# A change to a kernel

A Trainium2 kernel in raw Bass. Each change is traced through the code before it is run; then its result is given, and at the end why.

## The inputs

From the reference program:

~~~python
D_MODEL = 1024
BATCH = 1
SEQ = 1024
DEPTH = 1
D_MIX = D_MODEL
D_LRU = D_MIX // 2
LRU_BLOCKS = 8
LRU_BLOCK = D_LRU // LRU_BLOCKS
LRU_C = 8.0
CONV_W = 4
CONV_LEFT = 2
N_ATT_HEADS = 4
D_ATT = D_MIX - D_LRU
HEAD_DV = D_ATT // N_ATT_HEADS
HEAD_DK = HEAD_DV // 2
QK_W = N_ATT_HEADS * 2 * HEAD_DK
D_IN_PROJ = 2 * D_LRU + 2 * QK_W + D_ATT
SPLITS = [D_LRU, 2 * D_LRU, 2 * D_LRU + QK_W, 2 * D_LRU + 2 * QK_W]
N_BUCKETS = 32
MAX_DISTANCE = 128
Q_BLOCK = 128
N_EXPERTS = 16
EC_FACTOR = 2
D_FF_EXPERT = D_MODEL
EPS = 1e-6
D_PLE = 256
D_MIX_2 = 2 * D_MODEL
D_SSM = D_MIX_2 // 2
D_CONF = D_MIX_2 - D_SSM
SSM_HEAD_DIM = 64
SSM_HEADS = D_SSM // SSM_HEAD_DIM
SSM_GROUPS = 2
SSM_HPG = SSM_HEADS // SSM_GROUPS
SSM_STATE = 128
SSM_CONV_K = 4
CHUNK = 128
CONF_K = 31
LN_EPS = 1e-5
RMS_EPS = 1e-5
COLS = (D_SSM,
        D_SSM,
        SSM_GROUPS * SSM_STATE,
        SSM_GROUPS * SSM_STATE,
        SSM_HEADS,
        2 * D_CONF,
        D_CONF)
def setup_inputs(seed=0):
    out = dict(first_inputs(seed))
    for name, value in second_inputs(seed + 1).items():
        if name != "x":
            out[name + "_2"] = value
    return out
def setup_inputs(seed=0):
    import zlib
    import numpy as np
    out = dict(_drawn_inputs(seed))
    spreads = {}
    factors = {'lru_b_a': 2.707,
     'g_q': 8.0,
     'g_k': 8.0,
     'lambda_qk': 4.237,
     'g_attn_out': 6.791,
     'rel_bias': 4.001,
     'g_norm2': 3.363}
    for name, (base, spread) in spreads.items():
        noise = np.random.default_rng([zlib.crc32(name.encode()), seed]).standard_normal(out[name].shape)
        drawn = base * np.exp(spread * noise) if base else spread * noise
        out[name] = jnp.asarray(drawn.astype(out[name].dtype))
    for name, factor in factors.items():
        out[name] = (out[name] * factor).astype(out[name].dtype)
    return out
~~~

## The kernel

This version passes the check below. Parts that the changes do not touch are left out, as marked.

~~~python
import math
import numpy as np
import concourse.bass as bass
from concourse import mybir
from contextlib import ExitStack
F32 = mybir.dt.float32
F32R = mybir.dt.float32r
U32 = mybir.dt.uint32
ALU = mybir.AluOpType
ACT = mybir.ActivationFunctionType
AX = mybir.AxisListType
P = 128
D = 1024
S = 1024
KD = D // P
NT = S // P
# ... lines 17 to 23 left out
BIAS_W = (NT - 1) * P + S
LAM_INIT = 0.8 - 0.6 * math.exp(0.0)
E = 16
CAP = 2 * S // E
SH = 16
HPG = 8
# ... lines 30 to 33 left out
NU = 3
# ... lines 35 to 40 left out
def program(nc, A, one_hot, out):
# ... lines 42 to 44 left out
    tokens_acc = dram("tokens_acc", (S, D))
    ffn_in = dram("ffn_in", (S, D))
    h_emb = dram("h_emb", (S, D))
    spill = dram("spill", (28, P, S))
    cs_rows = dram("cs_rows", (P, P))
    ple_rows = dram("ple_rows", (S, D))
# ... lines 51 to 64 left out
    U_MOE = len(units)
# ... lines 66 to 74 left out
    start = {"cg": COL_GATE, "bc": COL_B, "xs": 0, "z": COL_Z}
    for name in IN2:
        kind, m = name[:-1], int(name[-1])
        units.append((COL_GLU + 256 * m, COL_GLU + 1024 + 256 * m) if kind == "glu"
                     else cols(w_in2, start[kind] + HALF * m))
    U_OUT2 = len(units)
    units += [cols(w_out2[D * k:D * k + D], HALF * n) for k in (1, 0) for n in range(2)]
# ... lines 82 to 85 left out
    with ctx:
# ... lines 87 to 89 left out
        def sem(name, kept=False):
            s = nc.alloc_semaphore(name=name)
            if not kept:
                first_block_sems.append(s)
            return s
        W_BASE = -(-nc.sbuf_base // 64) * 64
        W = sb("W", [P, NU, KD * HALF])
        ring = [W[:, s, :].rearrange("p (k n) -> p k n", k=KD) for s in range(NU)]
# ... lines 98 to 102 left out
        ident = sb("ident", [P, P])
# ... lines 104 to 110 left out
        Q = ctx.enter_context(nc.psum_tensor("Q", [P, 8, HALF], F32))
# ... lines 112 to 149 left out
        skip_col = small_cols(KD)
# ... lines 151 to 158 left out
        used_at = {}
# ... lines 160 to 184 left out
        def uses(first, products, per_unit, n_units):
            for i in range(n_units):
                used_at[first + i] = (products, per_unit * (i + 1))
        def send_units(sync, end):
            while sent[0] < min(end, U_END):
                u = sent[0]
                send_unit(sync, u)
                sent[0] += 1
        def send_unit(sync, u):
            s, was = home_of(u), [v for v in range(u) if home_of(v) == home_of(u)]
            if was:
                sync.wait_ge(*used_at[was[-1]])
            src = units[u]
            dst = moe_slot(s) if U_MOE <= u < U_IN2 else ring[s]
            if isinstance(src, tuple):
                for half, c0 in enumerate(src):
                    sync.dma_start(dst[:, :, 256 * half:256 * half + 256], cols(w_in2, c0, 256))\
                        .then_inc(w_ready[s], 16)
            else:
                sync.dma_start(dst, src).then_inc(w_ready[s], 16)
        def unit_level(u):
            return sum(32 if isinstance(units[v], tuple) else 16 for v in range(u + 1) if home_of(v) == home_of(u))
        def home_of(u):
            if U_MOE <= u < U_IN2:
                q = (u - U_MOE) % MOE_SLOTS
                return (U_MOE + q) % NU if q < NU else q
            if u < U_IN:
                return (0, 2)[u % 2]
            if u == U_GATE2 + 1:
                return (U_OUT + 1) % NU
            return (U_OUT2 + (u - U_OUT2) % 2) % NU if u >= U_OUT2 else u % NU
        def unit(pe, u):
            pe.wait_ge(w_ready[home_of(u)], unit_level(u))
            return ring[home_of(u)]
        def moe_slot(s):
            return W[:, s, :].rearrange("p (k n) -> p k n", k=4) if s < NU else tiles(26 + 4 * (s - NU), 4)
# ... lines 221 to 238 left out
        for i in range(6):
            used_at[U_GATE1 + i] = (mod_mm, 5 + i)
        for i in range(2):
            used_at[U_GATE2 + i] = (mod_mm, 11 + i)
# ... lines 243 to 261 left out
        def small_loads(queue):
            def col(dst, v):
                queue.dma_start(dst, v, allow_slow_non_contiguous=True).then_inc(small_in, 16)
                n_small.append(1)
# ... lines 266 to 281 left out
        x_lru = arena[:, 24 * 1024:24 * 1024 + NLRU * (S + TAPS - 1)].rearrange("p (m n) -> p m n", m=NLRU)
# ... lines 283 to 290 left out
        h1_high, h1_low = rounded("h1_high", 16, [P, KD, S]), rounded("h1_low", 0, [P, KD, S])
# ... lines 292 to 313 left out
        STEPS = 8
        readers = "v" * 4 + "sss" * STEPS + "s" * 4 + "v" * 8
        def feature_at(f):
            return f if f < 4 else 4 + 3 * (f - 4) if f < 4 + STEPS else 4 + 3 * STEPS + f - 4 - STEPS
        for i in range(4):
            used_at[U_IN + i] = (proj_mm, feature_at(4 * i + 3) + 1)
        used_at[U_V] = (proj_mm, 40)
# ... lines 321 to 324 left out
        with nc.Block() as block:
            @block.sync
            def _(sync):
# ... lines 328 to 340 left out
                send_units(sync, U_GATE1 + NU)
            @block.gpsimd
            def _(pool):
                g_link(nc.gpsimd.memset(ones[:], 1.0))
                g_link(nc.gpsimd.affine_select(out=ident[:], in_=ones[:], compare_op=ALU.is_equal, fill=0.0,
# ... lines 346 to 356 left out
            def _(pe):
                def turn_x(t):
# ... lines 359 to 361 left out
                    for k in range(KD):
                        ins = nc.tensor.transpose(Q[:, 2 * (t % 2) + k // 4, P * (k % 4):P * (k % 4) + P],
                                                  x_sb[:, t, P * k:P * k + P], ident[:])
# ... lines 365 to 377 left out
                def feature(f):
# ... lines 379 to 382 left out
                    for half in range(2):
                        at = slice(HALF * half, HALF * half + HALF)
# ... lines 385 to 388 left out
                def gates(j):
                    m, d = divmod(j, 2)
                    pe.wait_ge(xc_ready, m + 1)
                    for g in range(2):
                        n = 5 + 3 * j + g
                        pair_free(pe, n)
                        for half in range(2):
                            for q in range(2):
                                rows = slice(DK * q, DK * q + DK)
# ... lines 398 to 414 left out
                def early(f, k):
# ... lines 416 to 418 left out
                    for half in range(2):
                        at = slice(HALF * half, HALF * half + HALF)
# ... lines 421 to 426 left out
                nc.tensor.transpose(Q[:, 7, 0:4 * KD], row_stack, ident[0:4 * KD, 0:4 * KD]).then_inc(row_tr, 1)
# ... lines 428 to 462 left out
                for j in range(STEPS):
# ... lines 464 to 467 left out
                for f in range(4 + STEPS, FEATURES):
                    feature(f)
                for t in range(NT):
                    n = 32 + t
                    pair_free(pe, n)
                    for k in range(KD):
# ... lines 474 to 476 left out
                        at = slice(P * t, P * t + P)
# ... lines 478 to 481 left out
            def _(dve):
# ... lines 483 to 486 left out
                def add_rows(half):
                    at = slice(KD // 2 * half, KD // 2 * half + KD // 2)
# ... lines 489 to 506 left out
                def copy_x(m):
                    dve.wait_ge(proj_mm, m + 1)
                    nc.vector.tensor_copy(x_lru[:, m, LEFT:LEFT + S], bank2(m)).then_inc(proj_v, 1)
                def conv(m):
                    dve.wait_ge(proj_v, m + 1)
                    for j in range(TAPS):
                        w = conv_w[:, NLRU * j + m:NLRU * j + m + 1]
                        if j == 0:
                            ins = nc.vector.tensor_scalar(xc[:, m], x_lru[:, m, 0:S], w, conv_b[:, m:m + 1],
                                                          ALU.mult, ALU.add)
                        else:
                            ins = nc.vector.scalar_tensor_tensor(xc[:, m], x_lru[:, m, j:j + S], w, xc[:, m],
# ... lines 519 to 522 left out
                def recurrence(j):
# ... lines 524 to 537 left out
                    lru_level.append(counts["v"])
# ... lines 539 to 586 left out
                v_link(nc.vector.memset(x_lru[:, :, LEFT + S:], 0.0))
# ... lines 588 to 595 left out
                for j in range(STEPS):
# ... lines 597 to 608 left out
            def _(act):
# ... lines 610 to 630 left out
                def gates(j):
# ... lines 632 to 634 left out
                    for g, dst in enumerate((t_r, t_i)):
# ... lines 636 to 638 left out
                        nc.scalar.activation(dst, bank2(n % 4), ACT.Sigmoid, bias=lru_b[:, b0:b0 + 1])\
# ... lines 640 to 646 left out
                act.dma_start(row_stack[0:2 * KD], A["b_mod"][0, 0:2 * D].rearrange("(m p) -> m p", p=P)).then_inc(row_in, 16)
# ... lines 648 to 656 left out
                for t in range(NT):
# ... lines 658 to 662 left out
                    nc.scalar.activation(rstd[:, t:t + 1], ssq[:, t:t + 1], ACT.Sqrt, bias=eps_col, scale=1.0 / D)\
# ... lines 664 to 683 left out
                for j in range(STEPS):
# ... lines 685 to 689 left out
                evacuate(4 + STEPS)
                in_first(FEATURES - 1)
                for f in range(5 + STEPS, FEATURES):
                    evacuate(f)
                    if f == 5 + STEPS:
                        in_first(FEATURES)
                    in_first(FEATURES + f - 4 - STEPS)
# ... lines 697 to 706 left out
        QUARTER, REPEAT = S // 4, P // VECS
# ... lines 708 to 711 left out
        qk_parts = rounded("qk_parts", 3, [P, S])
# ... lines 713 to 719 left out
        y_high = [rounded(f"ylru_high{m}", t, [P, S]) for m, t in enumerate((6, 7, 8, 9))]
        y_low = rounded("ylru_low", 34, [P, NLRU, S])
# ... lines 722 to 736 left out
        with nc.Block() as block:
            @block.sync
            def _(sync):
                sync.dma_start(hot, one_hot).then_inc(hot_in, 16)
                for u in (4, 6, 8):
                    bias = A["b_mod"][0, HALF * u:HALF * u + D].rearrange("(o n) -> o n", o=1)
                    sync.dma_start(mod_rows[u][0:1], bias).then_inc(mod_in, 16)
                send_units(sync, U_OUT)
                sync.dma_start(mod_rows[10], bc_row(A["b_mod"][0, HALF * 10:HALF * 10 + D], D)).then_inc(late_bias_in, 16)
                send_units(sync, U_GATE2)
                sync.wait_ge(late_bias_in, 16)
            @block.gpsimd
            def _(pool):
                def choose(a, base, pattern, per_row):
# ... lines 751 to 753 left out
                    made.append(1)
# ... lines 755 to 770 left out
            def _(pe):
# ... lines 772 to 813 left out
                for b in range(HEADS):
                    ins = nc.tensor.transpose(Q[:, 7, P * b:P * b + P], qk_sum[:, b], ident[:])
# ... lines 816 to 842 left out
            def _(act):
# ... lines 844 to 872 left out
                nc.scalar.activation(tiles(5)[:, DK:P].rearrange("p (o e) -> p o e", e=VECS),
                                     ident[:].rearrange("p (o two e) -> p o two e", two=2, e=VECS)[:, :, 1],
# ... lines 875 to 910 left out
            def _(dve):
# ... lines 912 to 924 left out
                def low_rows(g):
# ... lines 926 to 931 left out
                    for q in range(4):
                        at = slice(32 * q, 32 * q + 32)
# ... lines 934 to 994 left out
        with nc.Block() as block:
            @block.tensor
            def _(pe):
                def scores(i):
                    h, t = divmod(i, NT)
                    for j in range(2):
                        if i:
                            pe.wait_ge(max_ready, 2 * (i - 1) + j + 1)
                        rows = slice(DK * j, DK * j + DK)
# ... lines 1004 to 1017 left out
                def turn_weights(i):
# ... lines 1019 to 1021 left out
                    for k in range(NT):
                        ins = nc.tensor.transpose(Q[:, 4 + k // 4, P * (k % 4):P * (k % 4) + P],
                                                  score[i % 3][0][:, P * k:P * k + P], ident[:])
# ... lines 1025 to 1034 left out
            def _(dve):
                def maxima(i):
                    h, t = divmod(i, NT)
                    bias = bias_all[:, h, P * (NT - 1 - t):P * (NT - 1 - t) + S]
# ... lines 1039 to 1102 left out
        att_high, att_low = rounded("att_high", 28, [P, HEADS, S]), rounded("att_low", 24, [P, HEADS, S])
# ... lines 1104 to 1133 left out
        p_sb = W[:, PLE_SLOT, 0:2 * D].rearrange("p (t q) -> p t q", t=NT)
        w_ple = W[:, PLE_SLOT, 2 * D:4 * D].rearrange("p (k n) -> p k n", k=2)
# ... lines 1136 to 1156 left out
        with nc.Block() as block:
            @block.sync
            def _(sync):
                sync.dma_start(gain2, bc_row(A["g_norm2"][0], D)).then_inc(gain2_in, 16)
# ... lines 1161 to 1173 left out
                send_units(sync, U_MOE)
# ... lines 1175 to 1181 left out
            def _(pe):
                def three(n, t, k):
                    bank, at = Q[:, (NT * n + t) % 4, :], slice(P * t, P * t + P)
# ... lines 1185 to 1198 left out
                def turn_heads(h):
# ... lines 1200 to 1202 left out
                    for t in range(NT):
                        ins = nc.tensor.transpose(Q[:, 4 + 2 * (h % 2) + t // 4, P * (t % 4):P * (t % 4) + P],
                                                  o_rows[:, h, t], ident[:])
                    ins.then_inc(att_tr, 1)
                def turn(t):
# ... lines 1208 to 1212 left out
                    for k in range(KD):
                        ins = nc.tensor.transpose(Q[:, 4 + k // 4, P * (k % 4):P * (k % 4) + P],
                                                  h2[t % 4][:, P * k:P * k + P], ident[:])
# ... lines 1216 to 1249 left out
                for j in range(2):
                    for t in range(NT):
                        ins = nc.tensor.transpose(Q[:, PLE_BANKS[2 * j + t // 4], P * (t % 4):P * (t % 4) + P],
                                                  p_sb[:, t, P * j:P * j + P], ident[:])
                ins.then_inc(p_tr, 1)
                pe.wait_ge(aff_ready, 1)
                for t in range(HT):
                    ins = nc.tensor.transpose(Q[0:PAIR, 4, P * t:P * t + P], aff_pair[:, t], ident[:])
# ... lines 1258 to 1272 left out
                nc.tensor.transpose(Q[:, 6, 0:E], best_v, ident[0:E, 0:E])
                nc.tensor.transpose(Q[:, 6, E:2 * E], best_f, ident[0:E, 0:E]).then_inc(top_tr, 1)
            @block.scalar
            def _(act):
# ... lines 1277 to 1287 left out
                for t in range(NT):
                    act.wait_ge(x2_ready, t + 1)
                    s_link(nc.scalar.activation(tiles(2), x2[:, t], ACT.Square, accum_out=ssq[:, t:t + 1]))
                    nc.scalar.activation(rstd[:, t:t + 1], ssq[:, t:t + 1], ACT.Sqrt, bias=eps_col, scale=1.0 / D)\
# ... lines 1292 to 1321 left out
            def _(pool):
# ... lines 1323 to 1330 left out
                for j in range(2):
                    pool.dma_start(skip_col[DK * j:DK * j + DK], skips[j].broadcast_to((DK, KD)),
# ... lines 1333 to 1338 left out
            def _(dve):
                def add_mix(n, t):
                    i = NT * n + t
                    dve.wait_ge(out_mm, i + 1)
                    half = slice(HALF * n, HALF * n + HALF)
# ... lines 1344 to 1424 left out
        w_high = [rounded(f"w_high{j}", f, [P, 2, D]) for j, f in enumerate((8, 10, 14, 16))]
        w_low = [rounded(f"w_low{j}", f, [P, 2, D]) for j, f in enumerate((18, 20, 22, 24))]
# ... lines 1427 to 1442 left out
        def weights_in(r, j):
# ... lines 1444 to 1446 left out
            return w_ready[home_of(U_MOE + q)], level
        def chunk_src(r, j):
            return moe_slot(home_of(U_MOE + place_of(r, j) // 2))[:, 2 * (j % 2):2 * (j % 2) + 2]
# ... lines 1450 to 1452 left out
        for u in range(UPE * E):
            used_at[U_MOE + u] = (moe_mm, 2 * u + 2)
# ... lines 1455 to 1468 left out
        hT_high, hT_low = rounded("hT_high", 16, [P, KD, S]), rounded("hT_low", 24, [P, KD, S])
# ... lines 1470 to 1489 left out
        folded = tiles(2)[:, 0:S // GROUPS]
# ... lines 1491 to 1513 left out
        vector_reads = [w for w in order if w[0] in ("value", "turn", "bc", "xs") or w[0] in ("mean", "var") and w[1]]
        chunks = [w for w in order if w[0] not in ("mean", "var", "turn")]
        act_list = []
        for i in range(len(chunks) + 4):
            if 0 <= i - 2 < len(chunks) and chunks[i - 2][0] in ("bc", "xs"):
                act_list.append(("first", chunks[i - 2]))
            if i < len(chunks):
                act_list.append(("high", i))
            for p in (i - 3, i - 2):
                if 0 <= p < len(chunks) and (chunks[p][0] in ("bc", "xs")) == (p == i - 3) and chunks[p][0] != "value":
                    act_list.append(("step", chunks[p]))
# ... lines 1525 to 1530 left out
        staged = [w for w in order if w[0] in ("cg", "xs", "z")]
        slot_of = {"cg": 0, "xs": 12, "z": 20}
        shorts = [w for w in order if w[0] in ("bc", "xs")]
# ... lines 1534 to 1540 left out
        FOLD = S // GROUPS
        conf_scaled, conf_act = sem("conf_scaled"), sem("conf_act")
        cg_in, cg_used = [sem(f"cg_in{j}") for j in range(4)], sem("cg_used")
        for i, name in enumerate(IN2):
            kind, m = name[:-1], int(name[-1])
            last = ("value", 2 * m + 1) if kind == "glu" else (kind, 4 * m + 3)
            used_at[U_IN2 + i] = (in2_mm, place[last] + 1)
# ... lines 1548 to 1559 left out
        STEPS = 2 * NT
        xs = tiles(24, KD)
        y_ssm = xs
        Y_BANKS, FROM_BANK, STATE_BANKS = (3, 4), 6, (5, 7)
        conf_high, conf_low = rounded("conf_high", 16, [P, KD, S]), rounded("conf_low", 8, [P, KD, S])
        conf_high_ready, conf_low_ready = sem("conf_high_ready"), sem("conf_low_ready")
        relu_ready = sem("relu_ready")
        spare, spare2 = (W[:, (U_OUT2 + j) % NU, :].rearrange("p (j n) -> p j n", j=4) for j in (2, 1))
        decayed = [spare2[:, 0], tiles(2), spare[:, 0]]
        conf_sq = [tiles(0), tiles(1), tiles(3), tiles(5), tiles(37)] + [spare2[:, j] for j in (0, 2, 3)]
        W2_Z6 = (32, 7)[chunks.index(("z", 6)) % 2]
        cs_bc = [spare2[:, 1], tiles(W2_Z6), spare[:, 1]]
        x_dt = [spare2[:, 2], tiles(4), spare[:, 2]]
        from_state = [spare[:, 3, HALF * j:HALF * j + HALF] for j in range(2)]
        state = tiles(3)
        xs_first = tiles(5).rearrange("p (k n) -> p k n", k=KD)
        turned = [spare2[:, 3, 2 * P:4 * P], tiles(37)[:, 0:2 * P]]
# ... lines 1577 to 1584 stand in the diff
        factor_ready, from_ready = sem("factor_ready"), sem("from_ready")
# ... lines 1586 to 1592 stand in the diff
            return cs_in[sums_place[i]], 16 * sums_place[:i + 1].count(sums_place[i])
        def send_sums(sync, i):
            rows = cs_rows[HPG * i:HPG * i + HPG].rearrange("(o h) n -> o (h n)", o=1)
            sync.dma_start(sums_of(i), rows.broadcast_to((P, HPG * P))).then_inc(sums_in(i)[0], 16)
        def segment_cols(j, i):
            c, g = divmod(i, 2)
            return keep[:, P * j + SH * c + HPG * g:P * j + SH * c + HPG * g + HPG]
        AHEAD = 2
        def pair_of(n):
            return (n + 2) % 4
        def product2(pe, n, i, k, halves):
            if chunks[i][0] == "dt":
                high, low, rows = w2_high[i % 2][:, :, 0:SH], w2_high[i % 2][:, :, SH:2 * SH], slice(0, SH)
            else:
                u, c0 = chunk_of(chunks[i])
                high, low, rows = w2_high[i % 2][:], ring_low[:, u % NU, :, c0:c0 + P], slice(0, P)
            for w, x in ((high, hT_high), (high, hT_low), (low, hT_high)):
# ... lines 1610 to 1627 left out
        with nc.Block() as block:
            @block.sync
            def _(sync):
                for u in range(MOE_SLOTS, UPE * E):
# ... lines 1632 to 1635 left out
                    s = home_of(U_MOE + u)
# ... lines 1637 to 1639 left out
                sync.dma_start(emb_g, bc_row(A["ln_emb_g_2"], D)).then_inc(vec_in, 16)
                send_units(sync, U_IN2 + NU - 1)
                sync.wait_ge(h_tr, E)
                sync.wait_ge(y_added, 16 * (E - 1))
                for t in range(NT):
                    if t == PICKED:
                        sync.wait_ge(*low_level(E, 1))
                        sync.dma_start(emb_b, bc_row(A["ln_emb_b_2"], D)).then_inc(vec_in, 16)
# ... lines 1648 to 1650 left out
                send_units(sync, U_IN2 + NU)
# ... lines 1652 to 1656 left out
            def _(pe):
                def turn_xe():
                    for k in range(KD):
                        ins = nc.tensor.transpose(Q[:, 6 + k // 4, P * (k % 4):P * (k % 4) + P],
                                                  xe[:, P * k:P * k + P], ident[:])
                    ins.then_inc(xe_tr, 1)
                def turn_h():
                    for k in range(KD):
                        ins = nc.tensor.transpose(Q[:, 6 + k // 4, P * (k % 4):P * (k % 4) + P],
                                                  h_e[:, P * k:P * k + P], ident[:])
# ... lines 1667 to 1717 left out
                def turn_vecs():
                    pe.wait_ge(small2_in, 16 * (4 + NT + 8))
                    for m in range(12):
                        bank, c0 = 5 + 2 * (m // 6), VROWS * (m % 6)
                        ins = nc.tensor.transpose(Q[:, bank, c0:c0 + VROWS], stack[:, P * m:P * m + P],
                                                  ident[0:VROWS, 0:VROWS])
# ... lines 1724 to 1726 left out
                for t in range(PICKED):
                    pe.wait_ge(xt_in[t], 16)
                    for n in range(2):
                        nc.tensor.matmul(Q[:, 4 + 2 * t + n, :], ident[:], xt[t][:, HALF * n:HALF * n + HALF],
# ... lines 1731 to 1737 left out
                for t in range(NT):
# ... lines 1739 to 1741 left out
                    for k in range(KD):
                        ins = nc.tensor.transpose(Q[:, 2 * (t % 2) + k // 4, P * (k % 4):P * (k % 4) + P],
                                                  xt[t][:, P * k:P * k + P], ident[:])
# ... lines 1745 to 1755 left out
            def _(act):
# ... lines 1757 to 1760 left out
                def rounded_turn(dst):
                    return nc.scalar.activation(dst[:], bank2(3).rearrange("p (k n) -> p k n", k=KD), ACT.Copy)
# ... lines 1763 to 1829 left out
            def _(dve):
                def low_part(t):
                    dve.wait_ge(emb_T, t + 1)
                    cols_t = slice(P * t, P * t + P)
# ... lines 1834 to 1849 left out
                def low_turn(dst, high):
                    return nc.vector.tensor_tensor(dst[:], bank2(3).rearrange("p (k n) -> p k n", k=KD),
# ... lines 1852 to 1858 left out
                def hidden(r, first=False):
# ... lines 1860 to 1863 left out
                    for n in range(2):
                        half = slice(HALF * n, HALF * n + HALF)
# ... lines 1866 to 1969 left out
                    pool.wait_ge(emb_gained, t + 1)
                    nc.gpsimd.tensor_tensor(xt[t], xt[t], emb_b, ALU.add).then_inc(emb_ready, 1)
                pool.wait_ge(vec_in, 32)
                shifted_rows(0)
                nc.gpsimd.memset(stack, 0.0).then_inc(vecs_zero, 1)
                shifted_rows(1)
                pool.wait_ge(vecs_zero, 1)
                rows = [(0, A["conf_conv_w_2"][0]), (31, A["conf_conv_b_2"]), (32, A["ssm_conv_w_2"][0]),
                        (36, A["ssm_conv_b_2"]), (37, A["conf_ln_g_2"]), (38, A["conf_ln_b_2"]),
                        (39, A["ssm_norm_g_2"]), (40, A["b_glu_2"][0].rearrange("(h n) -> h n", h=2))]
                for i, (r0, v) in enumerate(rows):
                    pool.dma_start(stack[r0:r0 + v.shape[0], 0:v.shape[1]], v).then_inc(small2_in, 16)
                    if i in (3, 7):
                        shifted_rows(2 + i // 4)
                for t in range(4, NT - 1):
                    shifted_rows(t)
        nc.clear_and_free_semaphores(middle_sems)
# ... lines 1987 to 1999 stand in the diff
                        sync.wait_ge(relu_ready, free[-1])
                        sync.wait_ge(factor_ready, free[-1])
                    send_sums(sync, i)
# ... lines 2003 to 2021 stand in the diff
                for j in range(2):
                    pool.wait_ge(stage_out[j], 16 * (KD // 2))
                for k in range(KD):
                    if k >= 4:
                        pool.wait_ge(cg_used, k - 3)
                    pool.dma_start(cg_sb[k % 4], spill[k]).then_inc(cg_in[k % 4], 16)
                for i in range(STEPS):
                    c, g = divmod(i, 2)
                    by_head = decayed[i % 3].rearrange("p (h n) -> p h n", h=HPG)
                    over_heads = cb[c % 2][:, g].rearrange("p (o n) -> p o n", o=1).broadcast_to((P, HPG, P))
                    pool.wait_ge(cb_ready, c + 1)
                    pool.wait_ge(decay_ready, i + 1)
                    nc.gpsimd.tensor_tensor(by_head, by_head, over_heads, ALU.mult).then_inc(m_ready, 1)
            @block.tensor
            def _(pe):
                def spread(n):
                    for g in range(GROUPS):
                        c0 = FOLD * (g % 2)
                        ins = nc.tensor.matmul(Q[:, 2 * pair_of(n) + g // 2, c0:c0 + FOLD],
                                               ident[:, 32 * g:32 * g + 1].broadcast_to((P, P)), folded,
                                               start=True, stop=True)
                    return ins
                def chunk(c):
                    cols_c = slice(P * c, P * c + P)
                    if c:
                        pe.wait_ge(xw_ready, 2 * c)
                        pe.wait_ge(turned_ready, c)
                        pe.wait_ge(cb_ready, c)
# ... lines 2050 to 2060 stand in the diff
                        ins = nc.tensor.matmul(Q[:, 2, 2 * P + P * g:3 * P + P * g], bc_conv[:, g, cols_c],
                                               bc_conv[:, 2 + g, cols_c], start=True, stop=True)
                    ins.then_inc(chunk_mm, 1)
                def carried(i):
                    c, g = divmod(i, 2)
                    pe.wait_ge(state_ready, i - 1)
                    if i >= 3:
                        pe.wait_ge(from_ready, i - 2)
                    nc.tensor.matmul(Q[:, FROM_BANK, :], bc_conv[:, 2 + g, P * c:P * c + P],
                                     state[:, HALF * g:HALF * g + HALF], start=True, stop=True).then_inc(from_mm, 1)
                def outputs(i):
                    c, g = divmod(i, 2)
                    pe.wait_ge(xw_ready, i + 1)
                    if i < 2:
                        pe.wait_ge(in2_s, s_level["z", 6 + i])
                    if c < NT - 1:
                        pe.wait_ge(turned_ready, c + 1)
                        if i >= 2:
# ... lines 2079 to 2084 left out
                    if i >= 2:
                        pe.wait_ge(y_out, i - 1)
                    bank = Y_BANKS[i % 2]
                    for m in range(HPG // 2):
                        cols_m = slice(P * m, P * m + P)
                        if c:
                            nc.tensor.matmul(Q[:, bank, cols_m], from_state[i % 2][:, cols_m], ident[:],
# ... lines 2092 to 2098 left out
                for n, (kind, m) in enumerate(order):
# ... lines 2100 to 2105 left out
                    if kind == "turn":
                        pe.wait_ge(scan_ready, 1)
                        for j, src in enumerate((dt_f, cs_f, w_f)):
                            ins = nc.tensor.transpose(Q[:, 2 * pair_of(n), P * j:P * j + P], src, ident[:])
# ... lines 2110 to 2136 left out
                for i in range(STEPS):
                    if i % 2 and i + 1 < STEPS:
                        chunk(i // 2 + 1)
                    outputs(i)
                    if 2 <= i + 1 < STEPS:
                        carried(i + 1)
            @block.scalar
            def _(act):
                def pair(what):
                    n = place[what]
                    act.wait_ge(in2_mm, n + 1)
                    return bank2(pair_of(n))
                def squares():
                    for k in range(KD):
                        act.wait_ge(centred, k + 1)
                        nc.scalar.activation(conf_sq[k], conf[:, k], ACT.Square).then_inc(sq_ready2, 1)
                def conf_silu(k):
                    act.wait_ge(conf_scaled, k + 1)
                    nc.scalar.activation(conf[:, k], conf[:, k], ACT.Silu, bias=vecs[:, k, 38:39],
                                         scale=vecs[:, k, 37:38]).then_inc(conf_act, 1)
                def decays(i):
                    act.wait_ge(*sums_in(i))
                    if i >= 3:
                        act.wait_ge(y_mm, i - 2)
                    cs_col = segment_cols(1, i)
                    for h in range(HPG):
# ... lines 2163 to 2168 stand in the diff
                                         ACT.Exp).then_inc(factor_ready, 1)
                    act.wait_ge(relu_ready, i + 1)
                    nc.scalar.activation(decayed[i % 3], decayed[i % 3], ACT.Exp, scale=-1.0).then_inc(decay_ready, 1)
                def read_turned(c):
                    act.wait_ge(chunk_mm, c + 1)
                    if c >= 2:
                        act.wait_ge(st_mm, 2 * (c - 1))
                    nc.scalar.activation(turned[c % 2], Q[:, 2, 0:256], ACT.Copy).then_inc(turned_ready, 1)
                def conf_high_part(t):
                    cols_t = slice(P * t, P * t + P)
                    nc.scalar.activation(conf_high[:, :, cols_t], conf[:, :, cols_t], ACT.Copy)\
                        .then_inc(conf_high_ready, 1)
                def scan_begin():
                    nc.scalar.activation(grown, keep[:, P:2 * P], ACT.Exp).then_inc(grown_ready, 1)
                    read_turned(0)
                    decays(0)
                    decays(1)
                nc.scalar.activation(dt_cols[:, 1:2], dt_cols[:, 1:2], ACT.Exp).then_inc(rate_ready, 1)
                for todo, what in act_list:
# ... lines 2188 to 2200 left out
                    if todo == "first":
                        src, dst, col = pair(what), short_dst(what), m if kind == "xs" else KD + m
                        if kind == "xs":
                            i = staged.index(what)
                            act.wait_ge(stage_out[i % 2], 16 * (i // 2))
                        nc.scalar.activation(dst, src, ACT.Identity, bias=vecs[:, col, 36:37], scale=vecs[:, col, 35:36])\
# ... lines 2207 to 2227 left out
                    elif kind == "xs":
                        act.wait_ge(in2_v, v_level[what])
                        i = staged.index(what)
                        ins = nc.scalar.activation(stage[i % 2], stage[i % 2], ACT.Silu)
                    elif kind in ("mean", "var") and m == 0:
                        func, bias, scale = (ACT.Copy, 0.0, 1.0) if kind == "mean" else (ACT.Sqrt, eps5_col, 1.0 / D)
                        ins = nc.scalar.activation(folded, pair(what)[:, 0:FOLD], func, bias=bias, scale=scale)
                    elif kind == "dt":
                        ins = nc.scalar.activation(dt_x, pair(what)[0:SH], ACT.Identity, bias=dt_cols[0:SH, 0:1])
                    ins.then_inc(in2_s, 1)
                    if kind == "dt":
                        act.wait_ge(in2_s, s_level[what])
                        for c in range(NT):
                            act.dma_start(dt_f[SH * c:SH * c + SH], dt_x[:, P * c:P * c + P]).then_inc(dt_folded, 16)
                    if what in staged:
                        act.wait_ge(in2_s, s_level[what])
                        act.dma_start(spill[slot_of[kind] + m], stage[i % 2]).then_inc(stage_out[i % 2], 16)
                    if what == ("mean", 0):
                        squares()
                for i in range(2, STEPS):
                    c, g = divmod(i, 2)
# ... lines 2249 to 2255 stand in the diff
                    if g:
                        conf_high_part(c)
                act.wait_ge(stage_out[0], 16 * (len(staged) // 2))
            @block.vector
            def _(dve):
                def long_tap(i, j):
                    w, u = vecs[:, i, CONF_K - 1 - j:CONF_K - j], u_sb[:, i % U_HELD]
                    if j == 0:
                        ins = nc.vector.tensor_scalar(conf[:, i], u, w, vecs[:, i, 31:32], ALU.mult, ALU.add)
                    else:
                        ins = nc.vector.scalar_tensor_tensor(conf[:, i, j:], u[:, 0:S - j], w, conf[:, i, j:],
                                                             ALU.mult, ALU.add)
                    if j == CONF_K - 1:
                        ins.then_inc(conf_ready, 1)
                        dve.wait_ge(conf_ready, i + 1)
                    else:
                        v_link(ins)
# ... lines 2273 to 2279 left out
                def short_conv(what):
                    n, i = place[what], shorts.index(what)
                    kind, m = what
                    col = m if kind == "xs" else KD + m
                    dve.wait_ge(first_tap, i + 1)
                    raw, dst = bank2(pair_of(n)), short_dst(what)
                    for j in range(1, 4):
                        ins = nc.vector.scalar_tensor_tensor(dst[:, j:], raw[:, 0:S - j], vecs[:, col, 35 - j:36 - j],
                                                             dst[:, j:], ALU.mult, ALU.add)
# ... lines 2289 to 2298 left out
                        long_tap(i, j)
                        taps_done[0] = q + 1
                def inputs(i):
                    c, g = divmod(i, 2)
                    dve.wait_ge(chunk_mm, c + 1)
                    if i == 1:
                        dve.wait_ge(stage_out[0], 16 * (len(staged) // 2))
                    if i >= 3:
                        dve.wait_ge(y_mm, i - 2)
                        dve.wait_ge(st_mm, i - 2)
                    xg = Q[:, g, :].rearrange("p (h n) -> p h n", h=HPG)
                    for j, part in enumerate((0, 2)):
                        dst = x_dt[i % 3][:, HALF * j:HALF * j + HALF].rearrange("p (h n) -> p h n", h=HPG)
                        per_head = segment_cols(part, i).rearrange("p (h o) -> p h o", o=1)
                        ins = nc.vector.tensor_tensor(dst, xg, per_head.broadcast_to((P, HPG, DK)), ALU.mult)
                    ins.then_inc(xw_ready, 1)
                def evac_y(i):
                    c, g = divmod(i, 2)
# ... lines 2317 to 2324 stand in the diff
                    dve.wait_ge(conf_high_ready, t + 1)
                    nc.vector.tensor_tensor(conf_low[:, :, P * t:P * t + P], conf[:, :, P * t:P * t + P],
                                            conf_high[:, :, P * t:P * t + P].bitcast(F32), ALU.subtract)\
                        .then_inc(conf_low_ready, 1)
                def chunk_cb(c):
                    if c >= 2:
                        dve.wait_ge(m_ready, 2 * (c - 1))
                    dve.wait_ge(chunk_mm, c + 1)
                    dve.wait_ge(turned_ready, c + 1)
                    nc.vector.tensor_tensor(cb[c % 2], Q[:, 2, 2 * P:4 * P].rearrange("p (g n) -> p g n", g=2),
                                            tri[:].rearrange("p (o n) -> p o n", o=1).broadcast_to((P, 2, P)),
                                            ALU.mult).then_inc(cb_ready, 1)
                def carried(i):
                    dve.wait_ge(from_mm, i - 1)
                    per_head = grown[:, HPG * i:HPG * i + HPG].rearrange("p (h o) -> p h o", o=1)
                    nc.vector.tensor_tensor(from_state[i % 2].rearrange("p (h n) -> p h n", h=HPG),
                                            Q[:, FROM_BANK, :].rearrange("p (h n) -> p h n", h=HPG),
                                            per_head.broadcast_to((P, HPG, DK)), ALU.mult).then_inc(from_ready, 1)
# ... lines 2343 to 2368 left out
                for p, what in enumerate(chunks):
# ... lines 2370 to 2375 left out
                    elif kind in ("bc", "xs"):
# ... lines 2377 to 2398 left out
                for k in range(KD):
                    nc.vector.scalar_tensor_tensor(conf[:, k], bank2(pair_of(n)), -1.0 / D, conf[:, k],
# ... lines 2401 to 2411 left out
                for k in range(KD):
# ... lines 2413 to 2419 left out
                    nc.vector.tensor_tensor(conf[:, k], conf[:, k], cg_sb[k % 4], ALU.mult).then_inc(cg_used, 1)
                dve.wait_ge(cg_used, KD)
                for i in range(STEPS):
# ... lines 2423 to 2429 left out
                    if i % 2 and i + 1 < STEPS:
                        chunk_cb(i // 2 + 1)
                    if 1 < i + 1 < STEPS:
                        inputs(i + 1)
                conf_low_part(0)
                evac_y(STEPS - 1)
        z_sb = tiles(0, KD)
        y_high, y_low = rounded("y_high", 16, [P, KD, S]), rounded("y_low", 24, [P, KD, S])
# ... lines 2438 to 2443 left out
        h1T_high, h1T_low = rounded("h1T_high", 16, [P, KD, S]), rounded("h1T_low", 24, [P, KD, S])
        unit_high = [rounded("unit_high", 34, [P, KD, HALF])[:], ring_low[:, (U_OUT2 + 2) % NU]]
# ... lines 2446 to 2472 left out
        for s in range(4):
            used_at[U_OUT2 + s] = (out2_mm, out2_level[s])
        for n in range(2):
            used_at[U_PLE + n] = (gate_mm, g_order.index((n, NT - 1)) + 1)
        def tile_cols(t):
            return slice(P * t, P * t + P)
# ... lines 2479 to 2481 left out
        with nc.Block() as block:
            @block.sync
            def _(sync):
                sync.wait_ge(stage_out[1], 16 * (len(staged) // 2))
                for g in range(2):
                    sync.dma_start(z_sb[:, 4 * g:4 * g + 4], spill[20 + 4 * g:24 + 4 * g].rearrange("m p n -> p m n"))\
                        .then_inc(z_in[g], 16)
                for dst, v in ((b_out, A["b_out_2"][0]), (ln1_g, A["ln1_g_2"][0])):
                    sync.dma_start(dst, bc_row(v, D)).then_inc(rows_in, 16)
                send_units(sync, U_OUT2 + 2)
# ... lines 2492 to 2499 left out
                sync.dma_start(ln1_b, bc_row(A["ln1_b_2"][0], D)).then_inc(ln1_b_in, 16)
                send_units(sync, U_OUT2 + 4)
# ... lines 2502 to 2504 left out
                for dst, v in ((ln2_g, A["ln2_g_2"][0]), (ln2_b, A["ln2_b_2"][0])):
                    sync.dma_start(dst, bc_row(v, D)).then_inc(tail_in, 16)
                send_units(sync, U_END)
# ... lines 2508 to 2514 left out
            def _(pool):
                for s in range(1, 6):
                    slot = home_of(U_OUT2 + s)
# ... lines 2518 to 2522 left out
            def _(pe):
                def product(s, t, bank, high, low, first=0, end=KD):
                    w_high, w_low = unit_high[s % 2], ring_low[:, home_of(U_OUT2 + s)]
# ... lines 2526 to 2533 left out
                def turn_h1(t):
# ... lines 2535 to 2537 left out
                    for k in range(KD):
                        ins = nc.tensor.transpose(Q[:, 2 * (t % 2) + k // 4, P * (k % 4):P * (k % 4) + P],
                                                  res[:, t, P * k:P * k + P], ident[:])
# ... lines 2541 to 2578 left out
            def _(act):
                def unit_high_part(s):
                    u = U_OUT2 + s
                    slot = home_of(u)
                    act.wait_ge(w_ready[slot], unit_level(u))
                    if s >= 2:
                        act.wait_ge(*used_at[u - 2])
# ... lines 2586 to 2593 left out
                def y_high_part(t):
                    act.wait_ge(out2_mm, NT + t + 1)
                    nc.scalar.activation(y_high[:, :, tile_cols(t)], y_ssm[:, :, tile_cols(t)], ACT.Copy)\
# ... lines 2597 to 2603 left out
                for b in range(KD):
                    act.wait_ge(gated_y, b + 1)
                    nc.scalar.activation(z_sb[:, b], y_ssm[:, b], ACT.Square).then_inc(ysq_ready, 1)
# ... lines 2607 to 2632 left out
            def _(dve):
# ... lines 2634 to 2643 left out
                def first_low(k):
                    dve.wait_ge(unit_high_ready, k + 1)
                    slot = home_of(U_OUT2)
# ... lines 2647 to 2652 left out
                def gate_y(b):
                    dve.wait_ge(z_in[b // 4], 16)
                    nc.vector.tensor_tensor(y_ssm[:, b], y_ssm[:, b], z_sb[:, b], ALU.mult).then_inc(gated_y, 1)
# ... lines 2656 to 2662 left out
                def y_low_part(t):
                    dve.wait_ge(y_high_ready, t + 1)
                    nc.vector.tensor_tensor(y_low[:, :, tile_cols(t)], y_ssm[:, :, tile_cols(t)],
# ... lines 2666 to 2690 left out
                for s in range(2):
                    for t in range(NT):
                        i, half = NT * s + t, slice(HALF * s, HALF * s + HALF)
# ... lines 2694 to 2708 left out
                for i, (s, t) in enumerate(y_order):
                    half = slice(HALF * (s - 2), HALF * (s - 2) + HALF)
# ... lines 2711 to 2727 left out
                for i, (n, t) in enumerate(g_order):
                    half, g = slice(HALF * n, HALF * n + HALF), gate_sb[i % 2][:, 0:HALF]
# ... lines 2730 to 2755 left out
def kernel(**inputs):
# ... lines 2757 to 2767 left out
    out = nc.dram_tensor("out_0_dram", (1, S, D), _mybir.dt.float32, kind="ExternalOutput").ap()
# ... lines 2769 to 2771 left out
~~~

## The check

Each version is built for the chip and then run in the instruction-level simulator with its race detector on. The run must end, and the outputs must be finite and agree with the reference within bounds. A version can fail by a data race, a semaphore race, a deadlock, NaN or inf, wrong values, a read of memory that it has not written, or a refusal by the build. The simulator fills memory that was never written with NaN and refuses most reads of bytes that still belong to an earlier tile. The race detector takes semaphore waits and drains, with what follows from them, as order. Queue order serves between TensorE's matmuls and transposes, except in the row-tile case below; on another engine it does not order a compute instruction's write after an earlier compute instruction's read, whatever the distance. It also counts as data races, when nothing orders them, two engines on one PSUM bank and 32-partition quadrant, reads included; two matmuls from different row tiles of one tiling mode into one bank and quadrant; and two Pool instructions in which different Q7 cores both read or both write the same 16 partitions, the cores being counted from each operand's start partition. A wait on an engine's compute instruction covers its earlier compute instructions. Most reads of SBUF or PSUM bytes last written under another tensor's name are refused, padding included.

## Change 1, to the kernel above

~~~diff
--- before.py
+++ after.py
@@ -1577,8 +1577,17 @@
         cb = [a.rearrange("p (g n) -> p g n", g=2)
               for a in (spare2[:, 3, 4 * P:6 * P], spare2[:, 3, 0:2 * P])]
         grown = spare2[:, 3, 6 * P:7 * P]
+        EARLY = 3
+        X_SLOT = home_of(U_OUT2)
+        x_early = W[:, X_SLOT, 0:EARLY * D].rearrange("p (k n) -> p k n", k=KD)
+        x_cols = (slice(0, P), slice(P, P + EARLY * P), slice(P + EARLY * P, 6 * P), slice(6 * P, S))
         xs_in = [sem(f"xs_in{n}") for n in range(4)]
-        cs_in = [sem(f"cs_in{j}") for j in range(3)]
+        cs_bc.append(W[:, X_SLOT, EARLY * D:])
+        cs_in = [sem(f"cs_in{j}") for j in range(4)]
+        def x_of(c):
+            if c == 0:
+                return xs_first
+            return x_early[:, :, P * (c - 1):P * c] if c <= EARLY else xs[:, :, P * c:P * c + P]
         chunk_mm, from_mm, y_mm, st_mm = sem("chunk_mm"), sem("from_mm"), sem("y_mm"), sem("st_mm")
         turned_ready, grown_ready, decay_ready, y_out = (sem(n) for n in ("turned_ready", "grown_ready",
                                                                           "decay_ready", "y_out"))
@@ -1586,7 +1595,7 @@
         cb_ready, xw_ready, m_ready, state_ready = (sem(n) for n in ("cb_ready", "xw_ready", "m_ready", "state_ready"))
         def decay_of(i):
             return chunk_decay[:, HPG * (i % 4):HPG * (i % 4) + HPG].rearrange("p (h o) -> p h o", o=1)
-        sums_place = [i if i < 2 else (i - 2) % 3 for i in range(STEPS)]
+        sums_place = [(0, 1, 3)[i] if i < 3 else (i - 3) % 3 for i in range(STEPS)]
         def sums_of(i):
             return cs_bc[sums_place[i]]
         def sums_in(i):
@@ -1987,13 +1996,11 @@
         with nc.Block() as block:
             @block.sync
             def _(sync):
-                send_units(sync, U_OUT2 + 1)
                 sync.wait_ge(cs_stored, 16)
                 sync.wait_ge(in2_mm, place["z", 3] + 1)
                 def send_xs(n):
-                    cols_n = (slice(0, P), slice(P, 2 * P), slice(2 * P, 4 * P), slice(4 * P, S))[n]
-                    sync.dma_start(xs[:, :, cols_n] if n else xs_first,
-                                   spill[12:20, :, cols_n].rearrange("m p n -> p m n")).then_inc(xs_in[n], 16)
+                    dst = (xs_first, x_early)[n] if n < 2 else xs[:, :, x_cols[n]]
+                    sync.dma_start(dst, spill[12:20, :, x_cols[n]].rearrange("m p n -> p m n")).then_inc(xs_in[n], 16)
                 def sums_behind(i):
                     free = [j + 1 for j in range(i) if sums_place[j] == sums_place[i]]
                     if free:
@@ -2003,19 +2010,22 @@
                 send_sums(sync, 0)
                 for j in range(2):
                     sync.wait_ge(stage_out[j], 16 * KD)
+                sync.wait_ge(*used_at[max(v for v in range(U_OUT2) if home_of(v) == X_SLOT)])
+                send_xs(1)
+                send_sums(sync, 2)
                 sync.wait_ge(in2_mm, place["var", 0] + 1)
                 send_xs(0)
                 sync.wait_ge(in2_mm, place["z", 6] + 1)
                 send_sums(sync, 1)
-                sums_behind(2)
+                sums_behind(3)
                 sync.wait_ge(in2_mm, len(order))
-                send_xs(1)
-                sums_behind(3)
-                send_xs(2)
                 for i in range(4, STEPS):
                     sums_behind(i)
-                    if i == 5:
-                        send_xs(3)
+                    if i in (5, 7):
+                        send_xs(2 + (i - 5) // 2)
+                    if i == 11:
+                        sync.wait_ge(y_out, 2 * (EARLY + 1))
+                        send_units(sync, U_OUT2 + 1)
             @block.gpsimd
             def _(pool):
                 pool.wait_ge(in2_mm, place["var", 0] + 1)
@@ -2050,11 +2060,11 @@
                     else:
                         pe.wait_ge(in2_s, s_level["var", 0])
                         pe.wait_ge(conf_scaled, KD)
-                    if c in (0, 1, 2, 4):
-                        pe.wait_ge(xs_in[(0, 1, 2, 2, 3)[c]], 16)
+                    for n in range(4):
+                        if x_cols[n].start == P * c:
+                            pe.wait_ge(xs_in[n], 16)
                     for k in range(KD):
-                        nc.tensor.transpose(Q[:, k // 4, P * (k % 4):P * (k % 4) + P],
-                                            xs[:, k, cols_c] if c else xs_first[:, k], ident[:])
+                        nc.tensor.transpose(Q[:, k // 4, P * (k % 4):P * (k % 4) + P], x_of(c)[:, k], ident[:])
                     for g in range(2):
                         nc.tensor.transpose(Q[:, 2, P * g:P * g + P], bc_conv[:, g, cols_c], ident[:])
                     for g in range(2):
@@ -2163,6 +2173,8 @@
                         ins = nc.scalar.activation(decayed[i % 3][:, P * h:P * h + P], sums_of(i)[:, P * h:P * h + P],
                                                    ACT.Relu, bias=cs_col[:, h:h + 1], scale=-1.0)
                     ins.then_inc(relu_ready, 1)
+                    if i == 2:
+                        read_turned(1)
                     if i >= 4:
                         act.wait_ge(state_ready, i - 3)
                     nc.scalar.activation(decay_of(i), sums_of(i).rearrange("p (h n) -> p h n", h=HPG)[:, :, P - 1:P],
@@ -2249,7 +2261,7 @@
                     decays(i)
                     if i == 2:
                         act.wait_ge(cg_used, KD)
-                    if g == 0:
+                    if g == 0 and c > 1:
                         read_turned(c)
                     if i == 2:
                         conf_high_part(0)
@@ -2317,8 +2329,7 @@
                     dve.wait_ge(y_mm, i + 1)
                     for m in range(4):
                         b, cols_c = 4 * g + m, slice(P * c, P * c + P)
-                        x_b = xs[:, b, cols_c] if c else xs_first[:, b]
-                        ins = nc.vector.scalar_tensor_tensor(y_ssm[:, b, cols_c], x_b, skip_col[:, b:b + 1],
+                        ins = nc.vector.scalar_tensor_tensor(y_ssm[:, b, cols_c], x_of(c)[:, b], skip_col[:, b:b + 1],
                                                              Q[:, Y_BANKS[i % 2], P * m:P * m + P], ALU.mult, ALU.add)
                     ins.then_inc(y_out, 1)
                 def conf_low_part(t):
~~~

### Trace

1. The hunks, in order.
- Hunk 1 adds `EARLY = 3`, `X_SLOT = home_of(U_OUT2)`, `x_early` (first 3072 columns of W slot X_SLOT), `x_cols`, a fourth `cs_bc` entry (columns 3072..4095 of that slot), a fourth `cs_in` semaphore, and `x_of(c)`.
- Hunk 2 changes `sums_place` to 0, 1, 3, then (i-3)%3.
- Hunks 3 and 4 (sync): the early `send_units(sync, U_OUT2 + 1)` goes; `send_xs` gets new targets; xs 1 and sums 2 are sent early; xs 2 and 3 go at i = 5 and 7; the unit is sent at i = 11 behind `y_out >= 8`.
- Hunk 5 (PE): the `xs_in` waits follow `x_cols`; transposes read `x_of(c)`.
- Hunks 6 and 7 (ACT): `read_turned(1)` moves inside `decays(2)`, after the Relus.
- Hunk 8 (DVE): `evac_y` reads `x_of(c)`.

2. Slots. `home_of(U_OUT2)` is `(U_OUT2 + 0) % 3`. `spare2` is slot (U_OUT2+2)%3 and `spare` is (U_OUT2+1)%3, so X_SLOT is the third slot, held by neither. The slot has KD*HALF = 4096 columns: `x_early` takes 0..3071 as (8, 384), and the new sums buffer 3072..4095, width 1024 = HPG*P. They are disjoint and in bounds.

3. Shapes. `x_cols` is 0:128, 128:512, 512:768, 768:1024. `x_early[:, :, P*(c-1):P*c]` for c = 1..3 covers 0..383, matching tokens 128..511. Chunks 4 and 5 come from xs 2, chunks 6 and 7 from xs 3. `x_of(c)[:, k]` is [P, 128]. The starts are 0, 128, 512, 768, so PE waits at c = 0, 1, 4, 6, each before its first read. Spill slots 12:20 are the xs tiles, stored by ACT; all are covered by `stage_out[j] >= 16*KD`: 24 staged over two semaphores means 12 each, and 8 each covers the first 16. If z follows xs in `order`, cg and xs are those 16; the passing order of slots and the unchanged wait before `send_xs(0)` give the same cover, and the new `send_xs(1)` stands after that wait too.

4. Can slot X_SLOT still hold a live weight when xs 1 lands? Sync waits on `used_at` for the greatest v < U_OUT2 whose home is X_SLOT. `home_of` for U_IN2..U_OUT2-1 is u % 3, so that v is U_OUT2-3, an IN2 unit, and `used_at` is `(in2_mm, place[last]+1)`. This is exactly the wait `send_unit` made through `was[-1]`. The last IN2 unit in that slot is used by PE from `w2_high` and `ring_low`, but the ACT and DVE reads of the ring that produce these feed the product, so the product's end covers them. Whether anything else uses the raw slot lies behind omitted lines; the old `send_units(sync, U_OUT2+1)` overwrote the whole slot behind the same wait and even earlier in the block.

5. Does the postponed wait order cause a deadlock? Previously the wait was first in the block; now it follows `cs_stored`, z 3, `send_sums(0)`, and `stage_out`. The semaphore `in2_mm` rises without needing the sums until the scan, so it closes. `stage_out` is still waited at 16*KD = 128. An equality race would need an equality wait, and there is none here.

6. Sums reuse. `sums_place`: i=0:0, 1:1, 2:3, 3:0, 4:1, 5:2, 6:0, 7:1, 8:2, 9:0, 10:1, 11:2, 12:0, 13:1, 14:2, 15:0. Place 2 is `spare[:, 1]`, first used at i=5; place 3 is used once. `sums_in(i)` counts earlier uses: i=2 gives (cs_in[3], 16); i=3 gives (cs_in[0], 32); i=5 gives (cs_in[2], 16). They agree with one 16 per send.

7. Is place 1, `tiles(W2_Z6)`, safe at i=1? It remains after `z 6`. Place 0 at i=3: `sums_behind(3)` has free=[1], waiting `relu_ready >= 1` and `factor_ready >= 1`, ACT's readers of sums 0. Place 1 at i=4: free=[2], needing 2. For i=5 free is empty, so no wait.

8. The question at place 2, i=5: may `spare[:, 1]` still be in use by an IN2 weight? Slot (U_OUT2+1)%3 is last held by U_OUT2-2. `send_sums` 5 follows `sync.wait_ge(in2_mm, len(order))`, so all products are done. Formerly place 2's first send was i=4, also behind that wait. This closes. `cs_rows` reads are ordered by `cs_stored`.

9. The sync order and progress. `sums_behind(3)` waits on `factor_ready >= 1`, ACT's `decays(0)` in `scan_begin`. That needs `sums_in(0)` and `read_turned(0)`, hence chunk 0, hence `xs_in[0]`, sent before. `decays(0)` ends with `relu_ready` and Exp. Then `sums_behind(4)` needs 2, from `decays(1)`, and sums 1 is sent earlier. Good. At i=5 xs 2 is sent, and at i=7 xs 3. `sums_behind(6)`: free=[1,4], needs relu 4, `decays(3)`. `sums_behind(7)`: free=[2,5], needs 5, `decays(4)`. PE chunk 4 (at i=7 in its loop) needs `xs_in[2]`, sent after only `sums_behind(5)`. Chunk 6 (i=11) needs `xs_in[3]`, sent after `decays(4)`. No cycle: `decays(4)` needs `y_mm >= 2`, met far earlier.

10. At i=11: `sums_behind(11)` has free=[6,9], needing relu 9. `y_out >= 8` means evac_y(0..7) are done, chunks 0..3. Sums 12 are held until then, and `evac_y(7)` needs `decays(7)` and sums 7, sent long before. Closes. Loading the unit then overwrites the entire slot: its readers are PE transposes of chunks 1..3, DVE reads in evac 2..7, and ACT reads of sums 2. `y_out >= 8` follows `y_mm >= 8`, whose outputs follow chunk 3 in the PE queue. ACT's sums 2 readers feed `decay_ready` 3, then `m_ready`; `outputs(2)`'s m wait is omitted, but `sums_behind(11)` already waits `relu_ready` and `factor_ready` at 9, covering ACT's readers.

11. xs 2 and 3 write into `tiles(24, KD)`, which is also `y_ssm`. What else lives there? `hT_low` is tiles 24..31; it is last read by the in2 products, and the sends are behind `in2_mm >= len(order)`. xs 2 covers columns 512..767 for all b, xs 3 768..1023. `evac_y` writes `y_ssm[:, b, cols_c]` with c the same chunk, so chunks 0..3 write columns 0..511, never touched by the DMAs now. Chunk 4+ writes follow `xs_in` by way of PE and `y_mm`. Does `evac_y` for c = 1..3 write over `hT_low` before it is spent? `y_mm` comes after all the products in PE's queue. Written names are also fine: the columns are written as `tiles(24, KD)` before the next block reads `y_ssm`.

12. The earlier arrival of sums 2 needs care: before, `decays(2)` could not start until `in2_mm >= len(order)` had let sync send it. `decays(2)` writes `decayed[2] = spare[:, 0]`, an IN2 weight slot. Could a product still need that slot? `for i in range(2, STEPS)` stands after the `act_list` loop, which holds a step for every z and dt chunk; each reads through `pair(what)`, which waits `in2_mm` at its own place. ACT is therefore ordered after the last product from that slot without the sums' help.

13. `read_turned(1)` now runs before ACT waits `cg_used >= KD`. It writes `turned[1] = tiles(37)[:, 0:2*P]`, also `conf_sq[4]`. ACT wrote that square and PE read it in the var product, queued ahead of chunk 1; `chunk_mm >= 2` covers it. Whether `cg_sb` shares tile 37 is in left-out lines, and nothing printed says it does.

14. Can `read_turned(1)` block? Chunk 1 needs `xw_ready >= 2`, `turned_ready >= 1`, `cb_ready >= 1` and `xs_in[1]`; none comes from `decays(2)`'s later Exps. `xw_ready` 2 comes from `inputs(1)`, behind `stage_out[0] >= 192`, whose DMAs ACT issued in its list. `turned_ready` counts once per c: c=0 in `scan_begin`, c=1 here, c=2.. in the loop under `c > 1`, so each level is met once. PSUM bank 2 is read by ACT before `chunk_cb(1)`, which waits `turned_ready >= 2`.

15. In `evac_y`, DVE takes `x_of(c)[:, b]` from SBUF with the PSUM operand from Q: one PSUM input, legal, all starting at partition 0. The order of DVE after the DMA runs through PE's `xs_in` wait and `y_mm`. For the unit's later consumer, `w_ready` still receives one 16 and `unit_level` is unchanged.

16. No fault appears. The riskiest new access is the reload of X_SLOT over `x_early` and sums 2; `sync.wait_ge(y_out, 2 * (EARLY + 1))`, together with `sums_behind(11)`, closes it. What remains is the unseen placement of `cg_sb`, and one more semaphore. The forecast is a pass.

Verdict before the run: it passes the check (chance of passing: 84 in 100).

### Result

The version deadlocked.

~~~text
DeadlockException: Deadlock detected!
simulate(): machine quiescent with 48 timeline(s) still parked — deadlock:
  core 0 I-10320: parked on SemWait { wait: SyncWait { sync_type: semaphore, id: 101, ant_name: Some("w_ready1"), wait_mode: sem_ge_imm, wait_value: Some(416), wait_reg: None }, receive_overhead_ns: 4 }
  core 0 I-11078: parked on SemWait { wait: SyncWait { sync_type: semaphore, id: 214, ant_name: Some("split_high"), wait_mode: sem_ge_imm, wait_value: Some(14), wait_reg: None }, receive_overhead_ns: 7 }
  core 0 I-7362: parked on SemWait { wait: SyncWait { sync_type: semaphore, id: 209, ant_name: Some("in2_mm"), wait_mode: sem_ge_imm, wait_value: Some(42), wait_reg: None }, receive_overhead_ns: 0 }
  core 0 I-7437: parked on SemWait { wait: SyncWait { sync_type: semaphore, id: 209, ant_name: Some("in2_mm"), wait_mode: sem_ge_imm, wait_value: Some(47), wait_reg: None }, receive_overhead_ns: 8 }
[cut]
~~~

## Trying a fix

The first lines show a wait for `w_ready1` at 416 and one for `split_high` at 14; two others want `in2_mm` at 42 and 47, and the rest is cut. `send_units(sync, end)` sends every unit from `sent[0]` up to `end`, not one. The last printed call before this block is `send_units(sync, U_IN2 + NU)`, so the deleted `send_units(sync, U_OUT2 + 1)` also carried the remaining input units, `U_IN2 + NU` to `U_OUT2 - 1`. The change moves them all to `i == 11`, behind `in2_mm` levels and `y_out` at 8, which need those very weights; the `w_ready1` wait is likely the first starved reader. A repair must send the input units at the block's start and keep only `U_OUT2` late. The block's first line is the place, as every later one stands behind `in2_mm`.

~~~diff
--- before.py
+++ after.py
@@ -1997,4 +1997,5 @@
             @block.sync
             def _(sync):
+                send_units(sync, U_OUT2)
                 sync.wait_ge(cs_stored, 16)
                 sync.wait_ge(in2_mm, place["z", 3] + 1)
~~~

The input units again go out in their old order behind their old `used_at` waits, and `sent[0]` then stands at `U_OUT2`, so the call at `i == 11` sends just that unit. The `w_ready` totals stay as before the change. The deadlock hid everything after it: the early sums, `x_early`, and `turned[1]` in tile 37 written before `cg_used` is waited for, with the place of `cg_sb` unprinted. Those orders look closed, so a pass is likely. Chance of passing: 84 in 100.

The patched version failed with a data race.

~~~text
RaceCondition: Single-core race (core 0)
WRITE(arena) without proper synchronization with prior op READ(arena) which is DVE instruction #1304, but this WRITE is only synchronized with DVE instructions through #1303.
Prior Instruction I-11657 : DVE TensorTensor wait:S[cg_in1]>=32 out=[dt.float32@arena_set+13312:[[38976, 128], [1, 1024]]] in=[dt.float32@arena_set+13312:[[38976, 128], [1, 1024]], dt.float32@arena_set+37888:[[38976, 128], [1, 1024]]] op=AluOpType.mult  update:S[cg_used]++1
Current Instruction I-10642 : ACT Activation wait:S[chunk_mm]>=2 out=[dt.float32@arena_set+37888:[[38976, 128], [1, 256]]] in=[dt.float32@Q_set+1024:[[4096, 128], [1, 256]], 0, 1, 0] func=ActivationFunctionType.Copy  update:S[turned_ready]++1
~~~

### A second try, on top of the first

The first fault is gone: the run gets past the starved units, and a race that the deadlock hid now shows. ACT's copy waits for `chunk_mm` at 2, so it is `read_turned(1)`, and it writes `turned[1]` at 37888 = 37 * 1024, tile 37. DVE instruction 1304 is the product of `conf` with `cg_sb`, waiting for `cg_in1` at 32. Its input at 37888 shows that `cg_sb[1]` is tile 37 too, and 32 on that semaphore marks its second load, k = 5. The change's `read_turned(1)` inside `decays(2)` runs before `act.wait_ge(cg_used, KD)`, which formerly stood between. ACT knows DVE only through 1303. The repair moves that wait in front of the early copy. `read_turned(0)` writes `spare2`, and later calls follow the wait.

~~~diff
--- before.py
+++ after.py
@@ -2176,4 +2176,5 @@
                     ins.then_inc(relu_ready, 1)
                     if i == 2:
+                        act.wait_ge(cg_used, KD)
                         read_turned(1)
                     if i >= 4:
@@ -2261,6 +2262,4 @@
                     c, g = divmod(i, 2)
                     decays(i)
-                    if i == 2:
-                        act.wait_ge(cg_used, KD)
                     if g == 0 and c > 1:
                         read_turned(c)
~~~

`cg_used` at 8 covers the product at k = 5, which is the last read of `cg_sb[1]`, so the copy into tile 37 is ordered. `conf_high_part(0)` still comes after the wait. The new risk is a cycle: the Exps of `decays(2)` now wait for all eight products, but the printed part of that loop needs only `cg_in` and earlier ACT work. A further race behind this one, over `x_early` or the unit reload, remains possible. Chance of passing: 86 in 100.

The patched version passed the check.

The second run passes. It confirms that an early `send_units` and `cg_used` awaited before `read_turned(1)` suffice together; the moved wait was not run alone, and nothing ran on a chip. The patch cures both faults and gives up the overlap of `decays(2)`'s Exps with the `cg_used` products. "every later one stands behind `in2_mm`" is false just after the `cs_stored` wait. The first try's "Those orders look closed" was false for tile 37, as its own run showed. The second try's argument that the `cg_used` products do not need the Exps of `decays(2)` rests on left-out lines of the DVE loop; the run that ended shows no cycle there.

## Why change 1 failed

The rule comes from the code: a wait is met only if its increment can be issued without it. Before the change, `send_units(sync, U_OUT2 + 1)` as the block's first line met it, since the loads went out ahead of this block's other sync waits. A chip would hang too; the Trainium skill's page "Debugging Trainium Hangs" names unsatisfiable semaphore waits as a cause.

The second fault has its own rule, from the check: a write by one engine over bytes that another engine reads must wait for that read. ACT's wait for `chunk_mm` orders the copy after PE's chunk, not after DVE's last use of tile 37. The order of ACT's stream alone, with the `cg_used` wait ahead of `read_turned(1)`, protected the tile before the change.

The trace in hindsight. Step 5 went wrong: "`in2_mm` rises without needing the sums until the scan, so it closes." It checked the sums but not the weights. It took the deleted call for the load of one unit, as did step 4, although `while sent[0] < min(end, U_END)` sends everything outstanding. Comparing the printed bounds `U_IN2 + NU` and `U_OUT2 + 1` shows the units in between.

Step 9's "No cycle" and step 15's claim that the unit's semaphore "still receives one 16" rest on the same assumption. Step 8's "all products are done" is conditional on a wait that is never met, and so is the "Closes" of step 10; step 16's "No fault appears" falls with them.

Step 2 exchanges two slots: `for j in (2, 1)` makes `spare` slot (U_OUT2+2)%3 and `spare2` slot (U_OUT2+1)%3. Step 8 therefore names U_OUT2-2 as the last unit in `spare`'s slot where it is U_OUT2-1. The wait for `len(order)` serves either.

Step 12 misstates the version before the change: there `sums_behind(2)`, which sends sums 2, stood ahead of `sync.wait_ge(in2_mm, len(order))`, so that wait did not hold `decays(2)` back. Its conclusion rests on ACT's own list and does not need the claim.

Step 13 saw that `read_turned(1)` now precedes the `cg_used` wait and asked whether `cg_sb` shares tile 37, but closed on "nothing printed says it does". The first try's run answers that it does and reports the race; in the patched version the wait stands first again. Step 16 still listed that placement as unseen.

To carry over. When a call that advances a shared load cursor is removed or delayed, list every item between the previous call's bound and its own, and check that no wait now ahead of the next call depends on one of them. When a write is moved ahead of a wait, treat that wait as its protection until the buffer's other users are known.
